# A change to a kernel

A Trainium2 kernel in raw Bass. Each change is traced through the code before it is run; then its result is given, and at the end why.

## The inputs

From the reference program:

~~~python
D_MODEL = 1024
BATCH = 1
SEQ = 256
DEPTH = 2
CHUNK = 64
Q_BLOCK = 128
EPS = 1e-6
A_HEADS = 8
A_HEAD_DIM = 64
A_WIDTH = A_HEADS * A_HEAD_DIM
KV_LATENT = 128
IDX_HEADS = 8
IDX_DIM = 64
TOPK_MAX = 256
B_WIDTH = D_MODEL - A_WIDTH
B_GROUPS = 4
B_GROUP_DIM = B_WIDTH // B_GROUPS
SGU_CHUNK = 128
POOL_WINDOWS = (2, 4, 8, 16)
C_GROUPS = len(POOL_WINDOWS)
C_GROUP_DIM = D_MODEL // C_GROUPS
N_GROUPS = 4
EXPERTS_PER_GROUP = 8
N_EXPERTS = N_GROUPS * EXPERTS_PER_GROUP
TOP_K_IN_GROUP = 2
D_EXPERT = 256
IN_SIZES = (A_WIDTH, KV_LATENT, IDX_HEADS * IDX_DIM, IDX_DIM, IDX_HEADS, B_WIDTH, B_WIDTH)
D_IN = sum(IN_SIZES)
IN_OFFSETS = tuple(int(o) for o in np.cumsum(IN_SIZES)[:-1])
N_EVEN = (DEPTH + 1) // 2
N_ODD = DEPTH // 2
kernel_name = "hybrid_dsa_sgu_pool_hmoe_trunk"
_drawn_inputs = setup_inputs
def setup_inputs(seed: int = 0) -> dict:
    key = jax.random.key(seed)
    ks = iter(jax.random.split(key, 32))
    f32 = jnp.float32
    D = D_MODEL
    def nrm(shape, scale):
        return jax.random.normal(next(ks), shape, f32) * scale
    def gain(shape):
        return 1.0 + 0.02 * jax.random.normal(next(ks), shape, f32)
    return {
        "x": nrm((BATCH, SEQ, D), 1.0),
        "c": nrm((BATCH, D), 1.0),
        "w_mod": nrm((DEPTH, D, 6 * D), 0.5 * D ** -0.5),
        "b_mod": nrm((DEPTH, 6 * D), 0.02),
        "norm_mix": gain((DEPTH, D)),
        "norm_ffn": gain((DEPTH, D)),
        "w_in": nrm((N_EVEN, D, D_IN), D ** -0.5),
        "kv_norm": gain((N_EVEN, KV_LATENT)),
        "w_kv_up": nrm((N_EVEN, KV_LATENT, 2 * A_HEAD_DIM), KV_LATENT ** -0.5),
        "sgu_norm": gain((N_EVEN, B_WIDTH)),
        "w_s": nrm((N_EVEN, B_GROUPS, SGU_CHUNK, SGU_CHUNK), SGU_CHUNK ** -0.5),
        "b_s": gain((N_EVEN, B_GROUPS, SGU_CHUNK)),
        "w_o": nrm((N_EVEN, D, D), D ** -0.5),
        "w_pool": nrm((N_ODD, C_GROUPS, C_GROUP_DIM, C_GROUP_DIM), C_GROUP_DIM ** -0.5),
        "pool_scale": gain((N_ODD, D)),
        "w_gr": nrm((DEPTH, D, N_GROUPS), D ** -0.5),
        "b_gr": nrm((DEPTH, N_GROUPS), 0.01),
        "w_er": nrm((DEPTH, D, N_EXPERTS), D ** -0.5),
        "b_er": nrm((DEPTH, N_EXPERTS), 0.01),
        "w_gate": nrm((DEPTH, N_EXPERTS, D, D_EXPERT), D ** -0.5),
        "w_up": nrm((DEPTH, N_EXPERTS, D, D_EXPERT), D ** -0.5),
        "w_down": nrm((DEPTH, N_EXPERTS, D_EXPERT, D), D_EXPERT ** -0.5),
        "norm_out": gain((D,)),
    }
def setup_inputs(seed=0):
    import zlib
    import numpy as np
    out = dict(_drawn_inputs(seed))
    spreads = {}
    factors = {'norm_mix': 3.066,
     'norm_ffn': 4.151,
     'kv_norm': 8.0,
     'sgu_norm': 8.0,
     'b_s': 7.337,
     'pool_scale': 5.902,
     'b_gr': 5.43,
     'b_er': 6.461,
     'norm_out': 2.812}
    for name, (base, spread) in spreads.items():
        noise = np.random.default_rng([zlib.crc32(name.encode()), seed]).standard_normal(out[name].shape)
        drawn = base * np.exp(spread * noise) if base else spread * noise
        out[name] = __import__('jax').numpy.asarray(drawn.astype(out[name].dtype))
    for name, factor in factors.items():
        out[name] = (out[name] * factor).astype(out[name].dtype)
    return out
~~~

## The kernel

This version passes the check below. Parts that the changes do not touch are left out, as marked.

~~~python
from contextlib import ExitStack
import concourse.bass as bass
from concourse import mybir
F32 = mybir.dt.float32
F32R = mybir.dt.float32r
I32 = mybir.dt.int32
ALU = mybir.AluOpType
ACT = mybir.ActivationFunctionType
AX = mybir.AxisListType.X
P = 128
EPS = 1e-6
CHUNK = 64
GELU_A, GELU_C = 0.044715, 0.7978845608028654
# ... lines 14 to 16 left out
def trunk(nc, x, c, w_mod, b_mod, norm_mix, norm_ffn, w_in, kv_norm, w_kv_up, sgu_norm, w_s, b_s, w_o,
          w_pool, pool_scale, w_gr, b_gr, w_er, b_er, w_gate, w_up, w_down, norm_out, out):
    T, D = x.shape[1:]
    L, NE, _, FE = w_gate.shape
    NG = w_gr.shape[2]
    EG = NE // NG
    TT, KT, FT = T // P, D // P, FE // P
    H, HD = 8, 64
    LAT = kv_norm.shape[1]
    HALF = 512
    SLOTS = 2 * T
    WIN = 64
# ... lines 29 to 33 left out
    RCOLS = NG + NE
    assert (T, D, L, NE, FE, NG, LAT, BW) == (256, 1024, 2, 32, 256, 4, 128, 512)
    with ExitStack() as ctx:
# ... lines 37 to 54 left out
        ident = sb("ident", [P, P])
        ones = sb("ones", [P, P])
        before = sb("before", [P, P])
# ... lines 58 to 69 left out
        stat = sb("stat", [P, 32])
# ... lines 71 to 79 left out
        rt = sb("rt", [P, 728])
# ... lines 81 to 94 left out
        gtmp, usq = scratch[:, 2048:3072].rearrange("p (t d) -> p t d", t=2), scratch[:, 3072:4096].rearrange("p (t d) -> p t d", t=4)
        qiT, qT, uT = ar(0, 1024, t=4), ar(2048, 1024, t=4), ar(3072, 1024, t=4)
        pT0, pT1 = ar(0, 1024), ar(0, 2048, s=2)
        vtk = ar(4096, 1024, t=2)
# ... lines 99 to 102 left out
        ws_raw = ar(3072, 512, g=4)
        score, keep, dist = ar(8192, 512, t=2), ar(8704, 512, t=2), ar(9216, 512, t=2)
        bsb, wsT = ar(9728, 512, g=4), ar(10240, 512, g=4)
        kiT, kT, v2 = ar(10752, 256), ar(11008, 256), ar(11264, 256, t=2)
        xnf = xn[:, :, :].rearrange("p a b -> p (a b)")
        catT = xnf.rearrange("p (k t) -> p k t", k=8)
# ... lines 109 to 126 left out
        bank = [ctx.enter_context(nc.psum_tensor(f"bank{i}", [P, 512], F32)) for i in range(8)]
# ... lines 128 to 192 left out
        def free_banks(eng, vec):
# ... lines 194 to 198 left out
            if columns_past and columns.index(columns_past[-1]) < 2:
                eng.wait_ge(S["col_turned"], columns.index(columns_past[-1]) + 1)
            elif columns_past:
                eng.wait_ge(S["col_kept"], columns.index(columns_past[-1]) - 1)
# ... lines 203 to 213 stand in the diff
            row_done row_kept band_ready x_scaled out_dve out_stored scale_ready dve_own pool_own""".split()
        S = {n: sem(n) for n in names}
        chunk_in = [sem(f"chunk_in{i}") for i in range(CH + 4)]
# ... lines 217 to 237 left out
        EARLY, SMALL, LATE = 5, 3, 5 + 4 * L
        block = ctx.enter_context(nc.Block())
        @block.sync
        def _(sp):
# ... lines 242 to 275 left out
            for n in range(FIRST - 1):
                slot_freed(sp, n)
                if slot_of(n) in (ARENA_A, ARENA_B) or plan[n] == m5b:
                    sp.wait_ge(S["p_turned"], 6)
                    sp.wait_ge(S["bT_ready"], 1)
                    sp.wait_ge(S["pv_done"], 4)
# ... lines 282 to 352 left out
        def _(pool):
            own = 0
            def done(ins):
                nonlocal own
                own += 1
                ins.then_inc(S["pool_own"], 1)
                pool.wait_ge(S["pool_own"], own)
            done(pool.memset(ident[:], 0.0))
            done(pool.affine_select(out=ident[:], in_=ident[:], compare_op=ALU.not_equal, fill=1.0, base=0,
# ... lines 362 to 368 left out
            pool.sem_inc(S["consts"], 1)
            def power(n):
                pool.wait_ge(S["mean_sq"], n + 1)
                pool.tensor_tensor(stat[:, 4:6], stat[:, 2:4], mhalf[:], ALU.pow).then_inc(S["inv_rms"], 1)
# ... lines 373 to 380 left out
            pool.tensor_tensor(join[:], ident[:, 0:RCOLS], ident[:, HD:HD + RCOLS], ALU.add)
# ... lines 382 to 384 left out
                                    pattern=[[1, P]], channel_multiplier=-1))
            done(pool.iota(slot_no[:], [[1, SLOTS]], base=0, channel_multiplier=0, allow_small_or_imprecise_dtypes=True))
# ... lines 387 to 392 stand in the diff
            pool.memset(win_i[0:1, PASSES * NE:PASSES * NE + 2], 0)
            done(pool.iota(eid_i[:], [[0, PASSES], [1, NE]], base=0, channel_multiplier=0))
            pool.sem_inc(S["consts"], 1)
            pool.wait_ge(chunk_in[slot_of(3)], arrivals(3))
            for dst, src in ((kvg[:], kv_norm[0].rearrange("(p o) -> p o", o=1)),
                             (wkv[:, 0, :], w_kv_up[0]),
                             (ws_raw, w_s[0].rearrange("g i j -> i g j"))):
                pool.dma_start(dst, src, allow_slow_non_contiguous=True).then_inc(S["small_in"], 16)
            pool.wait_ge(S["kv_ms"], 1)
            pool.tensor_tensor(stat[:, 10:12], stat[:, 8:10], mhalf[:], ALU.pow).then_inc(S["kv_inv"], 1)
# ... lines 403 to 416 left out
            pool.tensor_tensor(stat[:, 18:20], stat[:, 16:18], mhalf[:], ALU.pow).then_inc(S["ln_inv"], 1)
            inner, first = band[:, :, 0:EDGE], band[:, :, EDGE:EDGE + REACH]
            done(pool.memset(first, 1.0))
            for g in range(4):
# ... lines 421 to 429 left out
                pool.tensor_tensor(inner[:, g, :], inner[:, g, :], ident[:, 0:EDGE], ALU.subtract)
                done(pool.tensor_tensor(first[:, g, 0:P], first[:, g, 0:P], ident[:], ALU.subtract))
# ... lines 432 to 435 left out
            for t in range(TT):
                pool.wait_ge(S["mean_sq"], 5 + t)
                pool.tensor_tensor(stat[:, 4 + t:5 + t], stat[:, 2 + t:3 + t], mhalf[:, 0:1], ALU.pow).then_inc(S["inv_rms"], 1)
        @block.tensor
        def _(pe):
# ... lines 441 to 451 left out
            def vector(vec, parts=(0, 1)):
                for part in parts:
# ... lines 454 to 460 left out
                    if vec in GATE:
                        for half in range(2):
                            at = slice(half * HALF, (half + 1) * HALF)
# ... lines 464 to 484 left out
            def reduce(vec):
                pe.wait_ge(S["dve_used"], by_dve.index(halves(vec)[1]) + 1)
                shared = halves(vec)[0] in by_pe
                if not shared:
                    free_banks(pe, vec)
                if vec in GATE:
                    for half in range(2):
                        pe.matmul(bank[banks_of(vec)[half]][:, :], ones[:], vec_sum[vec][:, half * HALF:(half + 1) * HALF], start=True, stop=True
                                  ).then_inc(S["gate_done"], 1)
                else:
                    for q in range(4):
                        ins = pe.matmul(quadrant(vec, q), ones[:, 0:32], by_quadrant(vec_sum[vec], q, vec in NATURAL), start=not shared, stop=True)
                    ins.then_inc(S["reduced"], 1)
            def gate(vec, half):
                at = slice(half * HALF, (half + 1) * HALF)
# ... lines 500 to 521 left out
            def turn_raw(l, tiles=range(TT)):
                for t in tiles:
                    pe.wait_ge(S["x_ready"], 2 * TT * l + t + 1)
                    for kk in range(4):
                        for k in (2 * kk, 2 * kk + 1):
                            a = (k % 2) * T + t * P
                            ins = pe.transpose(bank[2 + kk][:, a:a + P], turned(x_res, t, k, False), ident[:])
# ... lines 529 to 533 left out
            def turn_keys():
                pe.wait_ge(S["kv_ready"], 1)
                for t in range(TT):
                    pe.transpose(bank[5][:, t * P:(t + 1) * P], kidup[:, t, :], ident[:])
                for t in range(TT):
                    ins = pe.transpose(bank[5][:, T + t * P:T + (t + 1) * P], kvn[:, t, :], ident[:])
                ins.then_inc(S["kt_turned"], 1)
            def by_channel(key, banks, first_done, before_second):
                w = arrived(key)
                for m in range(4):
                    if m == 2:
                        pe.wait_ge(*before_second)
                    for k in range(KT):
                        ins = pe.matmul(bank[banks[m // 2]][:, (m % 2) * T:(m % 2 + 1) * T], w[:, k, m * P:(m + 1) * P],
                                        hT[:, k, :], start=(k == 0), stop=(k == KT - 1))
                    if m == 1:
                        ins.then_inc(first_done, 1)
                        if key == ("in", "qi"):
                            turn_keys()
                ins.then_inc(S["chunk_done"], 1)
            pe.wait_ge(S["consts"], 1)
# ... lines 555 to 558 left out
            for q in range(4):
                ins = pe.matmul(bank[7][32 * q:32 * q + 32, 0:KT * 32].rearrange("p (k i) -> p k i", k=KT),
                                ident[:, GAIN_ROW:GAIN_ROW + 1].to_broadcast([P, 32]), by_quadrant(rows[:, :], q, True),
                                start=True, stop=True)
            ins.then_inc(S["gain_row"], 1)
# ... lines 564 to 571 left out
            by_channel(("in", "qi"), (6, 7), S["qi_done"], (S["gain_ready"], 1))
            def head_units(pairs, lhs, rhs, banks, done, consumed):
                for n in pairs:
# ... lines 575 to 578 left out
                    for i in range(per):
                        for u in (2 * n, 2 * n + 1):
                            r, k = divmod(unit_places(u)[1][i], 4)
                            r *= HD
                            ins = pe.matmul(bank[banks[u % 4]][:, i * span:(i + 1) * span],
                                            lhs[r:r + HD, k, t * P:(t + 1) * P], rhs[r:r + HD, 0:span],
# ... lines 585 to 590 stand in the diff
            units = qiT, kiT, (3, 4, 6, 5), S["score_done"], S["score_relu"]
# ... lines 592 to 605 stand in the diff
            for t in range(TT):
                ins = pe.matmul(bank[2][:, T + t * P:T + (t + 1) * P], kvnT[:, t * P:(t + 1) * P], wkv[:, 2, :],
                                start=True, stop=True)
# ... lines 609 to 619 left out
            def project_u(i):
                w = arrived(("in", "u"))
                pe.wait_ge(S["att_shift"], 6)
# ... lines 623 to 627 left out
            def turn_p(v):
                pe.wait_ge(S["att_ready"], v + 1)
                if v >= 2:
                    pe.wait_ge(S["pT_ready"], v - 1)
                if v < 2:
                    pe.wait_ge(S["att_shift"], 4 + v)
                b = bank[(5, 6)[v % 2]]
                places = unit_places(v)[1]
                for i in range(4):
                    src = att0[:, places[i], :] if v < 2 else att1[:, places[i % 2], (i // 2) * P:(i // 2 + 1) * P]
                    ins = pe.transpose(b[:, i * P:(i + 1) * P], src, ident[:])
                ins.then_inc(S["p_turned"], 1)
            def values(t):
                for b in range(2):
# ... lines 642 to 644 left out
                    ins.then_inc(S["pv_done"], 1)
            att = qT, kT, (6, 7, 2, 5), S["att_done"], S["att_shift"]
# ... lines 647 to 653 left out
            pe.wait_ge(S["v_kept"], 2)
            pe.wait_ge(S["pT_ready"], 2)
            values(0)
# ... lines 657 to 666 stand in the diff
                    ins = pe.matmul(bank[3 + g // 2][:, a:a + P], vtk[:, t, g * P:(g + 1) * P], wsT[:, g, :],
                                    start=True, stop=True)
            ins.then_inc(S["sgu_done"], 1)
            turn_p(4)
            turn_p(5)
            project_u(1)
# ... lines 673 to 688 stand in the diff
                    if part == 1:
                        ins.then_inc(S["mix_done"] if t == 0 else S["chunk_done"], 1)
            def norm_out_row(half, to):
                pe.matmul(to[:, :], ident[:, OUT_ROW:OUT_ROW + 1].to_broadcast([P, P]), rows[:, half * HALF:(half + 1) * HALF],
                          start=True, stop=True).then_inc(S["row_done"], 1)
            def rows_of(pair, b):
                for r, v in enumerate(pair):
                    for t in range(TT):
                        ins = pe.matmul(bank[b][:, r * T + t * P:r * T + (t + 1) * P], v[:, t:t + 1].to_broadcast([P, P]), ident[:],
                                        start=True, stop=True)
                ins.then_inc(S["rows_turned"], 1)
            def route(l):
# ... lines 701 to 708 left out
                def raw_logits():
                    for n, k in enumerate(by_arrival):
                        hT_ready(2 * l + 2, k)
                        at = (l * KT + k) * RCOLS
                        ins = pe.matmul(bank[6][HD * (n % 2):HD * (n % 2) + HD, 0:T], wroute_room[:, at:at + HD], hT[:, k, :],
# ... lines 714 to 893 left out
        def _(act):
            def parts(vec):
                act.wait_ge(S["chunk_done"], chunk_no["mod", 2 * mods.index(vec) + 1] + 1)
                for half in range(2):
                    act.copy(gates[:, GATE[vec], half * HALF:(half + 1) * HALF], bank[half][:, :]).then_inc(S["mod_split"], 1)
            def keep_gate(vec):
                for half in range(2):
                    act.wait_ge(S["gate_done"], 2 * gated.index(vec) + half + 1)
                    act.copy(gates[:, GATE[vec], half * HALF:(half + 1) * HALF], bank[banks_of(vec)[half]][:, :]).then_inc(S["mod_kept"], 1)
            def keep_column(vec):
                if vec in reduced:
                    act.wait_ge(S["reduced"], reduced.index(vec) + 1)
                else:
                    act.wait_ge(S["chunk_done"], chunk_no["mod", 2 * mods.index(vec) + 1] + 1)
                act.copy(blocks(stage_of(vec), vec), by_block(bank[banks_of(vec)[0]][:, 0:KT * 32], vec)).then_inc(S["col_kept"], 1)
            def squares(n):
                for half in range(2):
                    for t in range(TT):
# ... lines 912 to 915 left out
                        at = slice(half * HALF, (half + 1) * HALF)
                        act.activation(ar((9216 if n else 0) + t * D + half * HALF, HALF), x_res[:, t, at], ACT.Square,
                                       accum_out=stat[:, 20 + 2 * half + t:21 + 2 * half + t]).then_inc(S["square_sum"], 1)
            def modulated(n, l, which, dst, shifted=True):
# ... lines 920 to 923 left out
                for k in range(4):
                    act.wait_ge(S["xT_done"], 4 * n + k // 2 + 1)
                    src, a = bank[(POOLED[k // 2] if n == 2 else 2 + k // 2)][:, (k % 2) * T:(k % 2 + 1) * T], ab[:, l, which, k:k + 1]
                    if shifted:
                        ins = act.activation(dst[:, k, :], src, ACT.Identity, scale=a, bias=ab[:, l, which + 1, k:k + 1])
                    else:
                        ins = act.activation(dst[:, k, :], src, ACT.Identity, scale=a)
                    ins.then_inc(S["hT_act"], 1)
            act.wait_ge(S["c_in"], 16)
            act.activation(cs[:, 1, :], cs[:, 0, :], ACT.Tanh, scale=0.5).then_inc(S["c_tanh"], 1)
# ... lines 934 to 936 left out
            for vec in ((0, 3), (0, 5)):
                act.activation(vec_sum[vec], rows[:, :], ACT.Identity, scale=ident[:, BIAS_ROW[vec]:BIAS_ROW[vec] + 1]
                               ).then_inc(S["bias_kept"], 1)
            flat = lambda v: v.rearrange("p a b -> p (a b)")
            act.wait_ge(S["chunk_done"], chunk_no["in", "kv"] + 1)
            for t in range(TT):
                ins = act.activation(kvn[:, t, :], bank[0][:, t * 200:t * 200 + LAT], ACT.Square, accum_out=stat[:, 6 + t:7 + t])
            ins.then_inc(S["kv_sq"], 1)
            act.wait_ge(S["small_in"], 16 * SMALL)
            for w in range(2):
                for i in range(2):
                    ins = act.copy(wkv[:, 1 + w, i * HD:(i + 1) * HD], wkv[:, 0, w * HD:(w + 1) * HD])
            ins.then_inc(S["wkv_ready"], 1)
            for i, ready in enumerate((S["qi_done"], None)):
                if ready is not None:
                    act.wait_ge(ready, 1)
# ... lines 953 to 966 stand in the diff
                    act.wait_ge(S["q_done"], 1)
                else:
                    act.wait_ge(S["chunk_done"], chunk_no["in", "q"] + 1)
                act.copy(flat(qT[:, 2 * i:2 * i + 2, :]), bank[b][:, :]).then_inc(S["q_kept"], 1)
            act.wait_ge(S["kup_done"], 1)
            act.copy(arena[:, 11008:11520], bank[2][:, :]).then_inc(S["kup_kept"], 1)
            def keep_v(t):
                if t == 0:
                    act.wait_ge(S["v_done"], 1)
# ... lines 976 to 989 stand in the diff
                for h in heads:
                    a = att0[:, h, :] if t == 0 else att1[:, h, :]
                    ins = act.activation(a, a, ACT.Exp, scale=HD ** -0.5, bias=amax[:, t, h:h + 1], accum_out=asum[:, t, h:h + 1])
                ins.then_inc(S["att_exp"], 1)
            def keep_p(v):
                act.wait_ge(S["p_turned"], v + 1)
                if v == 2:
                    act.wait_ge(S["pv_done"], 2)
                b = bank[(5, 6)[v % 2]]
                if v < 2:
                    act.copy(pT0[:, v * 512:(v + 1) * 512], b[:, :]).then_inc(S["pT_ready"], 1)
                else:
# ... lines 1002 to 1014 stand in the diff
            def keep_row(half, source):
                act.wait_ge(S["row_done"], 1 + half)
                act.copy(gates[:, 0, half * HALF:(half + 1) * HALF], source[:, :]).then_inc(S["row_kept"], 1)
            def route(l):
                if l == 0:
                    keep_column((0, 4)), keep_column((0, 3))
                squares(2 * l + 1)
                if l == 1:
                    keep_column((1, 3))
# ... lines 1024 to 1027 left out
                for t in range(TT):
                    act.activation(xn_parts[:, 0, t], x_res[:, t, :], ACT.Identity, scale=stat[:, 4 + t:5 + t]
                                   ).then_inc(S["xn_part1"], 1)
                    if t == 0:
                        act.wait_ge(S["lg_done"], 2 * l + 1)
                        act.copy(raw_lg[l], bank[6][:, 0:T]).then_inc(S["xn_part1"], 1)
# ... lines 1034 to 1037 left out
                if l == 0:
                    keep_column((1, 1)), keep_column((1, 4))
                else:
                    parts((1, 5)), keep_row(0, bank[0]), keep_row(1, bank[1])
            def experts(l):
                e = E[l]
                def window(p, b):
                    for h in range(2):
# ... lines 1046 to 1048 left out
                        ins = act.copy(xw[:, b, h], xgT[:, :, bass.ds(start, WIN)])
                    ins.then_inc(e["xw_ready"], 1)
                def tanh(p):
# ... lines 1052 to 1054 left out
                    act.activation(th, bank[2][:, 0:FE], ACT.Tanh, scale=0.5).then_inc(e["gu_tanh"], 1)
                def keep_act(p, b):
                    act.wait_ge(e["act_turned"], p + 1)
                    act.copy(flat(actT[b]), bank[3][:, 0:FT * P]).then_inc(e["actT_ready"], 1)
                def high_y(p, b):
                    if not isinstance(p, int) or p >= 2:
                        act.wait_ge(e["comb_done"], p - 1)
                    for n in range(2):
                        at = slice(n * HALF, (n + 1) * HALF)
                        act.wait_ge(e["y_kept"], p * 2 + (n + 1))
                        act.copy(xn_parts[:, 0, b, at], y_s[:, b, at]).then_inc(e["y_hi"], 1)
# ... lines 1066 to 1079 left out
                def gathered(k):
                    act.wait_ge(S["xg_done"], KT * l + k + 1)
                    act.activation(xgT[:, k, 0:SLOTS], gather_bank(k)[:, :], ACT.Identity,
                                   scale=ab[:, l, 2, k:k + 1], bias=ab[:, l, 3, k:k + 1]).then_inc(S["xg_act"], 1)
                for part, ready in enumerate((S["xw_half"], e["xw_ready"])):
                    at = slice(4 * part, 4 * part + 4)
# ... lines 1086 to 1089 left out
                    act.wait_ge(S["xg_act"], 4 * l + 2 * part + 2)
                    act.wait_ge(S["xg_dve"], 4 * l + 2 * part + 2)
# ... lines 1092 to 1110 left out
            act.activation(xn[:, 0, :], xn[:, 0, :], ACT.Identity, scale=stat[:, 4:5]).then_inc(S["x_scaled"], 1)
        @block.vector
        def _(dve):
            own = 0
            def done(ins):
                nonlocal own
                own += 1
                ins.then_inc(S["dve_own"], 1)
                dve.wait_ge(S["dve_own"], own)
            tt, ts, stt = dve.tensor_tensor, dve.tensor_scalar, dve.scalar_tensor_tensor
            def mean_square(n):
# ... lines 1122 to 1124 left out
                stt(stat[:, 2:4], stat[:, 22:24], 1.0 / D, stat[:, 0:2], ALU.mult, ALU.add).then_inc(S["mean_sq"], 1)
# ... lines 1126 to 1131 left out
            def turned_column(vec, v):
                c, to = columns.index(vec), rt[:, v * KT * 32:(v + 1) * KT * 32]
                if c < 2:
                    dve.wait_ge(S["chunk_done"], chunk_no[halves(vec)[1]] + 1)
                    dve.tensor_copy(blocks(stage[:, 2 + c, :], vec), by_block(bank[banks_of(vec)[0]][:, 0:KT * 32], vec)
                                    ).then_inc(S["col_turned"], 1)
                    dve.wait_ge(S["col_turned"], c + 1)
# ... lines 1139 to 1189 left out
            def residual(gate, n, b, tmp, ready, value):
                t, at = n % 2, slice(n // 2 * HALF, (n // 2 + 1) * HALF)
                dve.wait_ge(ready, value)
                y = tmp[:, t * HALF:(t + 1) * HALF]
                done(tt(y, bank[b][:, :], gates[:, gate, at], ALU.mult))
                ins = tt(x_res[:, t, at], x_res[:, t, at], y, ALU.add)
# ... lines 1196 to 1199 left out
            done(stt(cs[:, 1, :], cs[:, 1, :], 1.0, cs[:, 0, :], ALU.add, ALU.mult))
            ts(cs[:, 2, :], cs[:, 1, :], 0.5, None, ALU.mult).then_inc(S["csb_ready"], 1)
# ... lines 1202 to 1205 left out
            dve.wait_ge(S["gain_row"], 1)
            turned = rt[:, 0:KT * 32]
            dve.transpose(turned, bank[7][:, 0:KT * 32]).then_inc(S["gain_ready"], 1)
            dve.wait_ge(S["gain_ready"], 1)
            done(dve.tensor_copy(gain_col[:, 3, :], turned.rearrange("p (k i) -> p k i", k=KT)[:, :, 0]))
            dve.wait_ge(S["kv_sq"], 1)
            ts(stat[:, 8:10], stat[:, 6:8], 1.0 / LAT, EPS, ALU.mult, ALU.add).then_inc(S["kv_ms"], 1)
            for t in range(TT):
                a = t * 200 + LAT
                dve.tensor_copy(kidup[:, t, :].rearrange("p (r d) -> p r d", r=2),
                                bank[0][:, a:a + HD].unsqueeze(1).to_broadcast([P, 2, HD]))
                ts(w8[:, t, :], bank[0][:, a + HD:a + HD + H], H ** -0.5, None, ALU.mult)
            dve.wait_ge(S["kv_inv"], 1)
            for t in range(TT):
                ins = ts(kvn[:, t, :], bank[0][:, t * 200:t * 200 + LAT], stat[:, 10 + t:11 + t], None, ALU.mult)
            ins.then_inc(S["kv_ready"], 1)
            accumulate((0, 2), 0)
            dve.wait_ge(S["small_in"], 16 * SMALL)
            dve.wait_ge(S["kt_turned"], 1)
            dve.tensor_copy(kiT, bank[5][:, 0:T]).then_inc(S["kiT_ready"], 1)
            ts(kvnT, bank[5][:, T:2 * T], kvg[:, 0:1], None, ALU.mult).then_inc(S["kvnT_ready"], 1)
            accumulate((0, 2), 1)
            dve.wait_ge(S["kv_ready"], 1)
            for u in range(6):
# ... lines 1230 to 1232 left out
                for i, h in enumerate(heads):
                    r = relu[:, u % 2, i * span:(i + 1) * span]
                    s, w = score[:, t, 0:span], w8[:, t, head_at(h):head_at(h) + 1]
                    if h == 0:
                        ins = ts(s, r, w, None, ALU.mult)
                    else:
                        ins = stt(s, r, w, s, ALU.mult, ALU.add)
                    if i < per - 1:
                        done(ins)
                ins.then_inc(S["score_added"], 1)
                dve.wait_ge(S["score_added"], u + 1)
# ... lines 1244 to 1251 stand in the diff
                for r in range(TOPK // 8):
# ... lines 1253 to 1264 stand in the diff
                dve.wait_ge(S["v_tanh"], 1)
                done(stt(flat(vtk), flat(gtmp), 1.0, flat(vtk), ALU.add, ALU.mult))
                for t in range(TT):
                    done(dve.bn_stats(rt[:, 660 + 6 * t:666 + 6 * t], vtk[:, t, :]))
                    done(dve.bn_aggr(rt[:, 680 + 2 * t:682 + 2 * t], rt[:, 660 + 6 * t:666 + 6 * t]))
                    ins = ts(stat[:, 16 + t:17 + t], rt[:, 681 + 2 * t:682 + 2 * t], 0.25, EPS, ALU.mult, ALU.add)
# ... lines 1271 to 1280 stand in the diff
                span, b = (P, T)[t], bank[(6, 7, 2, 5)[u % 4]]
                views = [(att0 if t == 0 else att1)[:, h, 0:span] for h in heads]
                for i, (h, a) in enumerate(zip(heads, views)):
                    slope = 2.0 ** (-8.0 * (head_at(h) + 1) / H)
                    ins = stt(a, dist[:, t, 0:span], -slope * HD ** 0.5, b[:, i * span:(i + 1) * span], ALU.mult, ALU.add)
                done(ins)
                for h, a in zip(heads, views):
                    ins = dve.tensor_tensor_reduce(a, a, keep[:, t, 0:span], 1.0, NEVER, ALU.add, ALU.max, amax[:, t, h:h + 1])
                done(ins)
                m = amax[:, t, heads[0]:heads[-1] + 1]
                ts(m, m, -HD ** -0.5, None, ALU.mult).then_inc(S["att_shift"], 1)
            def divide(u):
                dve.wait_ge(S["att_exp"], u + 1)
                t, heads = unit_places(u)
                s = asum[:, t, heads[0]:heads[-1] + 1]
                done(dve.reciprocal(s, s))
                for h in heads:
# ... lines 1298 to 1310 stand in the diff
            for g in range(4):
                src = bank[3 + g // 2][:, (g % 2) * T:(g % 2 + 1) * T].rearrange("p (n i) -> p n i", n=2)
                ins = stt(catT[:, 4 + g, :].rearrange("p (n i) -> p n i", n=2), src, sgug[:, g:g + 1],
                          bsb[:, g, :].unsqueeze(1).to_broadcast([P, 2, P]), ALU.mult, ALU.add)
            ins.then_inc(S["sgu_kept"], 1)
# ... lines 1316 to 1322 stand in the diff
            dve.wait_ge(S["sgu_kept"], 1)
            stt(catT[:, 4:8, :], catT[:, 4:8, :], 0.5, uT, ALU.mult, ALU.mult).then_inc(S["bT_ready"], 1)
# ... lines 1325 to 1334 left out
            def first_max(oh, src, mx, eq, n):
                done(dve.tensor_reduce(mx, src, AX, ALU.max))
                wide = mx.unsqueeze(2).to_broadcast([P, TT, n])
                done(tt(eq, src, wide, ALU.is_equal))
                done(tt(eq, eq, rank[:, 8 - n:8].unsqueeze(1).to_broadcast([P, TT, n]), ALU.mult))
                done(dve.tensor_reduce(rt_m, eq, AX, ALU.max))
                done(tt(oh, eq, rt_m.unsqueeze(2).to_broadcast([P, TT, n]), ALU.is_equal))
            def route(l):
# ... lines 1343 to 1347 left out
                def low_parts(t):
                    dve.wait_ge(S["inv_rms"], 2 * l + 2)
                    dve.wait_ge(S["xn_part1"], 3 * l + 2 * t + 1)
                    stt(xn_parts[:, 1, t], x_res[:, t, :], stat[:, 4 + t:5 + t], xn_parts[:, 0, t].bitcast(F32), ALU.mult, ALU.subtract
# ... lines 1352 to 1355 left out
                done(tt(shift_lg, bank[(0, 7)[l]][:, 0:RCOLS], shift_lg, ALU.add))
                dve.wait_ge(S["lg_done"], 2 * l + 2)
                lg = v3(0, RCOLS)
                for t in range(TT):
                    ins = stt(lg[:, t, :], bank[6][:, T + t * 64:T + t * 64 + RCOLS], stat[:, 4 + t:5 + t], shift_lg, ALU.mult, ALU.add)
                done(ins)
                ohg, gmax, pg = v3(94, NG), rt[:, 72:74], rt[:, 92:94]
                first_max(ohg, lg[:, :, 0:NG], gmax, v3(102, NG), NG)
                tt(v3(74, NG), lg[:, :, 0:NG], gmax.unsqueeze(2).to_broadcast([P, TT, NG]), ALU.subtract).then_inc(S["g_shift"], 1)
                el = rt[:, 112:176].rearrange("p (t g e) -> p t g e", t=TT, g=NG)
                for t in range(TT):
                    ins = tt(el[:, t], lg[:, t, NG:RCOLS].rearrange("p (g e) -> p g e", g=NG),
# ... lines 1368 to 1371 left out
                oh1, oh2, e2, m1, m2 = v3(194, EG), v3(244, EG), v3(226, EG), rt[:, 192:194], rt[:, 242:244]
                first_max(oh1, eg, m1, v3(210, EG), EG)
                done(stt(e2, oh1, FAR, eg, ALU.mult, ALU.add))
                first_max(oh2, e2, m2, v3(210, EG), EG)
                tt(rt_dd, m2, m1, ALU.subtract).then_inc(S["e_pair_in"], 1)
# ... lines 1377 to 1381 left out
                tt(asg[:], asg1, asg2, ALU.add).then_inc(S["asg_ready"], 1)
# ... lines 1383 to 1395 left out
                for t in range(TT):
                    s1, s2 = slot[0][:, t:t + 1], slot[1][:, t:t + 1]
                    done(ts(pick[:, t, :], slot_no[:], s2, None, ALU.is_equal))
                    stt(sel[:, t, :], slot_no[:], s1, pick[:, t, :], ALU.is_equal, ALU.add).then_inc(S["sel_ready"], 1)
# ... lines 1400 to 1403 left out
                for h in range(2):
                    at = slice(h * WIN, (h + 1) * WIN)
# ... lines 1406 to 1417 left out
                ts(grp_i[0:1, l:l + 1], shifts[0:1, 0:1], NE / XS / WIN, None, ALU.mult).then_inc(S["win_ready"], 1)
# ... lines 1419 to 1435 left out
            def positions():
# ... lines 1437 to 1440 left out
                for q in range(PASSES):
                    at = slice(q * NE // 2, (q + 1) * NE // 2)
                    ins = ts(pos_in[:, at], pos_cnt, pos_row[:, q:q + 1], None, ALU.is_gt)
                done(ins)
                for q in range(PASSES):
                    at = slice(q * NE // 2, (q + 1) * NE // 2)
                    ins = stt(pos[:, at], pos_off, pos_row[:, q:q + 1], pos_in[:, at], ALU.add, ALU.mult)
                done(ins)
            def experts(l):
                e = E[l]
                def silu_mul(p):
                    dve.wait_ge(e["gu_tanh"], p + 1)
                    stt(gl, th, 1.0, bank[2][:, 0:FE], ALU.add, ALU.mult).then_inc(e["gl_ready"], 1)
# ... lines 1454 to 1459 left out
                def places(p, b):
# ... lines 1461 to 1466 left out
                    ts(hot, by_token[:, 0, :], pos_now, None, ALU.is_equal).then_inc(e["places_step"], 1)
                    dve.wait_ge(e["places_step"], p * 2 + 2)
                    stt(sel[:, b, 0:T], by_token[:, 1, :], pos_now, hot, ALU.is_equal, ALU.add).then_inc(e["sel_kept"], 1)
                    dve.tensor_tensor_reduce(gate_a, gate_a, gate_b, 1.0, 0.0, ALU.add, ALU.max, slot_gate[:, b:b + 1]
                                             ).then_inc(e["slot_gate"], 1)
                def keep_y(p, b):
# ... lines 1473 to 1475 left out
                    for n in range(2):
                        at = slice(n * HALF, (n + 1) * HALF)
# ... lines 1478 to 1480 left out
                    for n in range(2):
                        at = slice(n * HALF, (n + 1) * HALF)
# ... lines 1483 to 1485 left out
                def group(i):
                    for b in range(2):
# ... lines 1488 to 1492 left out
                        if n == 1:
                            dve.wait_ge(S["rows_turned"], 2 * l + 2)
                            dve.tensor_copy(flat(by_token[:, 2:4, :]), bank[6][:, :]).then_inc(S["rows_dve"], 1)
# ... lines 1496 to 1513 left out
            def combined(l):
                for i in range(4):
                    t, at = i % 2, slice((i // 2) * HALF, (i // 2 + 1) * HALF)
# ... lines 1517 to 1525 left out
            for half in range(2):
                at = slice(half * HALF, (half + 1) * HALF)
                tt(gates[:, 2, at], bank[half][:, :], rows[:, at], ALU.mult).then_inc(S["mod_split"], 1)
# ... lines 1529 to 1538 left out
            for t in range(TT):
                at = slice(t * HALF, (t + 1) * HALF)
                tt(xn[:, 0, at], x_res[:, 0, at], gates[:, 0, at], ALU.mult).then_inc(S["x_scaled"], 1)
                dve.wait_ge(S["square_sum"], 2 * TT * 4 + TT + t + 1)
                stt(stat[:, 2 + t:3 + t], stat[:, 22 + t:23 + t], 1.0 / D, stat[:, t:t + 1], ALU.mult, ALU.add).then_inc(S["mean_sq"], 1)
            dve.wait_ge(S["inv_rms"], 6)
            stt(xn[:, 1, :], x_res[:, 1, :], stat[:, 5:6], gates[:, 0, :], ALU.mult, ALU.mult).then_inc(S["out_dve"], 1)
# ... lines 1546 to 1561 left out
~~~

## The check

Each version is built for the chip and then run in the instruction-level simulator with its race detector on. The run must end, and the outputs must be finite and agree with the reference within bounds. A version can fail by a data race, a semaphore race, a deadlock, NaN or inf, wrong values, a read of memory that it has not written, or a refusal by the build. The simulator fills memory that was never written with NaN and refuses most reads of bytes that still belong to an earlier tile.

## Change 1, to the kernel above

~~~diff
--- before.py
+++ after.py
@@ -203,11 +203,11 @@
         names = """c_in x_in early_in small_in late_in fold_done consts c_tanh csb_ready
             chunk_done bias_kept dve_used reduced xn_part1 xn_part2 wpool_in mod_split gate_done mod_kept col_turned col_kept ab_ready
             square_sum mean_sq inv_rms xn_ready xT_done hT_act hT_dve x_half x_ready
-            ws_turned wsT_copied wsT_ready gain_row gain_ready
+            ws_turned wsT_copied gain_row gain_ready
             qi_done qi_kept kv_sq kv_ms kv_inv wkv_ready kv_ready kt_turned kiT_ready kvnT_ready
             kup_done kup_kept q_done q_kept v_done v_kept v_poly v_tanh ln_ms ln_inv vln_ready
             u_done u_kept u_poly u_tanh u_ready score_done score_relu score_added
-            att_done att_shift att_exp att_ready p_turned pT_ready pv_done cat_act cat_dve
+            att_done att_shift att_exp att_ready p_turned pT_ready pv_done cat_act ln_bias
             mix_done sgu_done sgu_kept bT_ready
             lg_done g_shift e_group e_pair_in e_pair asg_ready tot_done tot_ready off_done
             slot_ready sel_ready rows_turned rows_act rows_dve xg_done xg_act xg_dve xw_half win_ready
@@ -387,6 +387,10 @@
             for t in range(TT):
                 done(pool.iota(dist[:, t, :], [[-1, T]], base=t * P, channel_multiplier=1,
                                allow_small_or_imprecise_dtypes=True))
+            pool.tensor_scalar(keep, dist, -1.0, 0.0, ALU.mult, ALU.max)
+            done(pool.tensor_scalar(dist, dist, 0.0, None, ALU.max))
+            done(pool.tensor_tensor(dist, dist, keep, ALU.add))
+            done(pool.memset(wsT[CHUNK:P, :, 0:CHUNK], 0.0))
             done(pool.iota(rank[:], [[-1, 8]], base=8, channel_multiplier=0, allow_small_or_imprecise_dtypes=True))
             done(pool.iota(lane[:], [[0, 1]], base=0, channel_multiplier=1, allow_small_or_imprecise_dtypes=True))
             done(pool.tensor_scalar(lane[WIN:P, :], lane[WIN:P, :], -float(WIN), None, ALU.add))
@@ -585,6 +589,12 @@
                                             start=True, stop=True)
                             if i == per - 1:
                                 ins.then_inc(done, 1)
+            pe.wait_ge(S["small_in"], 16 * SMALL)
+            pe.wait_ge(S["consts"], 2)
+            pe.wait_ge(S["col_turned"], 2)
+            for g in range(4):
+                ins = pe.transpose(bank[1][:, g * P:(g + 1) * P], ws_raw[:, g, :], ident[:])
+            ins.then_inc(S["ws_turned"], 1)
             pe.wait_ge(S["kiT_ready"], 1)
             pe.wait_ge(S["qi_kept"], 2)
             pe.wait_ge(S["kvnT_ready"], 1)
@@ -592,14 +602,10 @@
             head_units((0, 1), *units)
             vector((1, 0), (0,))
             head_units((2,), *units)
-            pe.wait_ge(S["small_in"], 16 * SMALL)
-            pe.wait_ge(S["consts"], 2)
-            for g in range(4):
-                ins = pe.transpose(bank[7][:, g * P:(g + 1) * P], ws_raw[:, g, :], ident[:])
-            ins.then_inc(S["ws_turned"], 1)
             pe.wait_ge(S["score_relu"], 4)
             reduce((0, 2))
-            by_channel(("in", "q"), (1, 7), S["q_done"], (S["wsT_copied"], 1))
+            pe.wait_ge(S["wsT_copied"], 1)
+            by_channel(("in", "q"), (1, 7), S["q_done"], (S["qi_kept"], 2))
             pe.wait_ge(S["mod_kept"], 2)
             pe.wait_ge(S["wkv_ready"], 1)
             pe.matmul(bank[2][:, 0:T], wkv[:, 1, :], kvnT, start=True, stop=True)
@@ -657,10 +663,8 @@
             project_u(0)
             turn_p(2)
             turn_p(3)
-            pe.wait_ge(S["cat_act"], 1)
-            pe.wait_ge(S["cat_dve"], 1)
+            pe.wait_ge(S["cat_act"], 2)
             pe.wait_ge(S["vln_ready"], 1)
-            pe.wait_ge(S["wsT_ready"], 1)
             for t in range(TT):
                 for g in range(4):
                     a = (g % 2) * T + t * P
@@ -673,16 +677,16 @@
             pe.wait_ge(S["sgu_kept"], 1)
             pe.wait_ge(S["pT_ready"], 6)
             values(1)
-            pe.wait_ge(S["cat_act"], 2)
-            pe.wait_ge(S["cat_dve"], 2)
+            reduce((0, 4))
+            pe.wait_ge(S["cat_act"], 4)
             pe.wait_ge(S["u_kept"], 2)
             for half in range(2):
                 w = arrived(("out", half))
                 for part, t in ((0, 0), (0, 1), (1, 0), (1, 1)) if half == 0 else ((0, 0), (1, 0), (0, 1), (1, 1)):
                     if half == 0 and (part, t) == (1, 0):
                         pe.wait_ge(S["bT_ready"], 1)
-                    if half == 1 and (part, t) == (0, 1):
-                        reduce((0, 4)), reduce((0, 3))
+                    if half == 1 and (part, t) == (0, 0):
+                        reduce((0, 3))
                     for k in range(4 * part, 4 * part + 4):
                         ins = pe.matmul(bank[(3, 4, 6, 7)[2 * half + t]][:, :], catT[:, k, t * P:(t + 1) * P], w[:, k, :],
                                         start=(k == 0), stop=(k == KT - 1))
@@ -953,14 +957,17 @@
                 else:
                     act.wait_ge(S["chunk_done"], chunk_no["in", "qi"] + 1)
                 act.copy(flat(qiT[:, 2 * i:2 * i + 2, :]), bank[6 + i][:, :]).then_inc(S["qi_kept"], 1)
+            act.wait_ge(S["ws_turned"], 1)
+            act.wait_ge(S["consts"], 2)
+            turned_ws = bank[1][:, :].rearrange("p (g i) -> p g i", g=4)
+            act.copy(wsT[0:CHUNK], turned_ws[0:CHUNK])
+            act.copy(wsT[CHUNK:P, :, CHUNK:P], turned_ws[CHUNK:P, :, CHUNK:P]).then_inc(S["wsT_copied"], 1)
             for u in range(6):
                 act.wait_ge(S["score_done"], u + 1)
                 if u >= 2:
                     act.wait_ge(S["score_added"], u - 1)
                 act.activation(relu[:, u % 2, :], bank[(3, 4, 6, 5)[u % 4]][:, :], ACT.Relu, scale=HD ** -0.5
                                ).then_inc(S["score_relu"], 1)
-            act.wait_ge(S["ws_turned"], 1)
-            act.copy(flat(wsT), bank[7][:, :]).then_inc(S["wsT_copied"], 1)
             keep_gate((0, 2))
             for i, b in enumerate((1, 7)):
                 if i == 0:
@@ -976,14 +983,14 @@
                 else:
                     act.wait_ge(S["chunk_done"], chunk_no["in", "v"] + 1)
                 act.copy(vtk[:, t, :], bank[3 + t][:, :])
-                act.activation(gtmp[:, t, :], bank[3 + t][:, :], ACT.Square).then_inc(S["v_kept"], 1)
+                act.activation(gtmp[:, t, :], bank[3 + t][:, :], ACT.Square, scale=GELU_A ** 0.5).then_inc(S["v_kept"], 1)
             def keep_u(i):
                 if i == 0:
                     act.wait_ge(S["u_done"], 1)
                 else:
                     act.wait_ge(S["chunk_done"], chunk_no["in", "u"] + 1)
                 act.copy(flat(uT[:, 2 * i:2 * i + 2, :]), bank[(7, 2)[i]][:, :])
-                act.activation(flat(usq[:, 2 * i:2 * i + 2, :]), bank[(7, 2)[i]][:, :], ACT.Square).then_inc(S["u_kept"], 1)
+                act.activation(flat(usq[:, 2 * i:2 * i + 2, :]), bank[(7, 2)[i]][:, :], ACT.Square, scale=GELU_A ** 0.5).then_inc(S["u_kept"], 1)
             def exps(u):
                 act.wait_ge(S["att_shift"], u + 1)
                 t, heads = unit_places(u)
@@ -1002,13 +1009,20 @@
                     a = unit_places(v)[1][0] * P
                     act.copy(pT1[:, :, a:a + 2 * P], b[:, :].rearrange("p (s q) -> p s q", s=2)).then_inc(S["pT_ready"], 1)
             def keep_heads(t):
-                act.wait_ge(S["pv_done"], 2 * t + 1)
-                act.copy(catT[0:HD, 0:4, t * P:(t + 1) * P], bank[3][0:HD, :].rearrange("p (k q) -> p k q", k=4)
-                         ).then_inc(S["cat_act"], 1)
+                act.wait_ge(S["pv_done"], 2 * t + 2)
+                for b in range(2):
+                    at = slice(b * HD, (b + 1) * HD)
+                    act.copy(catT[at, 0:4, t * P:(t + 1) * P], bank[3 + b][at, :].rearrange("p (k q) -> p k q", k=4)
+                             ).then_inc(S["cat_act"], 1)
             exps(0), exps(1), exps(2), exps(3), keep_v(0), exps(4), exps(5), keep_v(1), keep_p(0), keep_p(1)
             act.wait_ge(S["v_poly"], 1)
             act.activation(flat(gtmp), flat(gtmp), ACT.Tanh, scale=GELU_C).then_inc(S["v_tanh"], 1)
-            keep_heads(0), keep_column((1, 0)), keep_u(0), keep_p(2), keep_p(3), keep_p(4), keep_p(5), keep_u(1)
+            keep_heads(0), keep_column((1, 0))
+            act.wait_ge(S["ln_bias"], 1)
+            for t in range(TT):
+                ins = act.activation(vtk[:, t, :], vtk[:, t, :], ACT.Identity, scale=stat[:, 18 + t:19 + t], bias=stat[:, 16 + t:17 + t])
+            ins.then_inc(S["vln_ready"], 1)
+            keep_u(0), keep_p(2), keep_p(3), keep_p(4), keep_p(5), keep_u(1)
             keep_heads(1)
             act.wait_ge(S["u_poly"], 1)
             act.activation(flat(usq), flat(usq), ACT.Tanh, scale=GELU_C).then_inc(S["u_tanh"], 1)
@@ -1244,8 +1258,7 @@
             for t in range(TT):
                 done(dve.memset(score[0:CHUNK, t, (t + 1) * P - CHUNK:(t + 1) * P], NEVER))
             def gelu_poly(sq, v, after):
-                done(ts(sq, sq, GELU_A, 1.0, ALU.mult, ALU.add))
-                tt(sq, sq, v, ALU.mult).then_inc(after, 1)
+                stt(sq, sq, 1.0, v, ALU.add, ALU.mult).then_inc(after, 1)
             flat = lambda v: v.rearrange("p a b -> p (a b)")
             def select(t):
                 s = score[:, t, 0:(t + 1) * P]
@@ -1253,12 +1266,9 @@
                     done(dve.max(best[:], s))
                     done(dve.match_replace(s, best[:], s, TAKEN))
                 done(ts(keep[:, t, 0:(t + 1) * P], s, TAKEN, FAR, ALU.not_equal, ALU.mult))
+            dve.wait_ge(S["consts"], 2)
             select(0)
             select(1)
-            dve.wait_ge(S["wsT_copied"], 1)
-            dve.memset(wsT[CHUNK:P, :, 0:CHUNK], 0.0).then_inc(S["wsT_ready"], 1)
-            dve.wait_ge(S["consts"], 2)
-            done(stt(flat(dist), flat(dist), -1.0, flat(dist), ALU.mult, ALU.max))
             def gelu_v():
                 dve.wait_ge(S["v_kept"], 2)
                 gelu_poly(flat(gtmp), flat(vtk), S["v_poly"])
@@ -1271,10 +1281,8 @@
                 ins.then_inc(S["ln_ms"], 1)
                 dve.wait_ge(S["ln_inv"], 1)
                 done(ts(stat[:, 18:20], stat[:, 18:20], 0.5, None, ALU.mult))
-                for t in range(TT):
-                    ins = ts(vtk[:, t, :], vtk[:, t, :], rt[:, 680 + 2 * t:681 + 2 * t], stat[:, 18 + t:19 + t],
-                             ALU.subtract, ALU.mult)
-                ins.then_inc(S["vln_ready"], 1)
+                means = rt[:, 680:684].rearrange("p (t n) -> p n t", t=TT)[:, 0]
+                stt(stat[:, 16:18], means, -1.0, stat[:, 18:20], ALU.mult, ALU.mult).then_inc(S["ln_bias"], 1)
             def shift(u):
                 dve.wait_ge(S["att_done"], u + 1)
                 t, heads = unit_places(u)
@@ -1298,13 +1306,8 @@
                     a = (att0 if t == 0 else att1)[:, h, 0:(P, T)[t]]
                     ins = ts(a, a, asum[:, t, h:h + 1], None, ALU.mult)
                 ins.then_inc(S["att_ready"], 1)
-            def keep_heads(t):
-                dve.wait_ge(S["pv_done"], 2 * t + 2)
-                dve.tensor_copy(catT[HD:P, 0:4, t * P:(t + 1) * P], bank[4][HD:P, :].rearrange("p (k q) -> p k q", k=4)
-                                ).then_inc(S["cat_dve"], 1)
             shift(0), shift(1), shift(2), shift(3), divide(0), divide(1), shift(4), shift(5), divide(2), divide(3), divide(4), divide(5)
             gelu_v()
-            keep_heads(0)
             accumulate((0, 4), 1)
             dve.wait_ge(S["late_in"], 16 * LATE)
             dve.wait_ge(S["sgu_done"], 1)
@@ -1316,7 +1319,6 @@
             accumulate((0, 3), 0)
             dve.wait_ge(S["u_kept"], 2)
             gelu_poly(flat(usq), flat(uT), S["u_poly"])
-            keep_heads(1)
             dve.wait_ge(S["u_tanh"], 1)
             stt(flat(uT), flat(usq), 1.0, flat(uT), ALU.add, ALU.mult).then_inc(S["u_ready"], 1)
             dve.wait_ge(S["u_ready"], 1)
~~~

### Trace

1. Hunks in order.
   - Names: drops `wsT_ready` and `cat_dve`, adds `ln_bias`.
   - Pool: forms |dist| through `keep` and memsets `wsT[CHUNK:P, :, 0:CHUNK]`, before `consts` 2.
   - PE: the four `ws_raw` transposes move before the score units, into bank 1 instead of bank 7. The q projection waits `wsT_copied` before bank 1 and `qi_kept` 2 before bank 7.
   - PE: the SGU matmuls wait `cat_act` 2 and `vln_ready`. `reduce((0, 4))` moves ahead of the `cat_act` 4 and `u_kept` 2 waits. `reduce((0, 3))` moves to the start of half 1.
   - ACT: copies `wsT` in two pieces, squares with a scale, keeps both head halves (banks 3 and 4), and applies the layer-norm affine to `vtk`.
   - DVE: one-step GELU polynomial, `consts` wait before `select`, bias into `stat[:, 16:18]`, and no `keep_heads`.

2. Pool distance. For p=0, j=5, t=0, `dist` = -5. `keep` = max(5, 0) = 5, `dist` = max(-5, 0) = 0, sum 5. For p=9, j=2, `keep` = max(-7, 0) = 0, `dist` = 7, sum 7. For t=1, p=127, j=0 the value is 255. All are absolute values, as the removed `stt` gave. The first instruction carries no increment. The second works on the same partitions on the same engine, so on the chip each core keeps its own order, and the wait on its completion stands before the sum. The Trainium skill's GPSIMD page warns only of partitions that a different core wrote; here every element stays in its own partition.

3. Does early use of `keep` (arena 8704-9215) race with DVE? `select` writes `keep` by `ts(keep...)`, and `dve.wait_ge(S["consts"], 2)` now stands before `select(0)`. The later `dist` reads in `shift` sit behind the same wait. Memory is [P, 2, 256] on both sides. Other early tenants of 8704 or 10240 would be in lines left out. The printed first square pass uses 0-2047, and arena chunk slots wait for `p_turned` 6, `bT_ready` and `pv_done` 4.

4. `wsT` (10240-10751). Pool zeroes rows 64-127, columns 0-63 of each group. ACT writes rows 0-63 whole and rows 64-127, columns 64-127. These are disjoint and cover everything. PE reads `wsT` after its own waits on `consts` 2 and `wsT_copied` 1. ACT's first copy has no increment, but the second follows it on a strict FIFO engine and carries `wsT_copied`. So `wsT_ready` is not missed.

5. Is bank 1 free for the early transposes? The old q projection wrote bank 1 after the score units, with (1,0) already partly accumulated and unread until `keep_column((1, 0))`; so (1,0) is not in bank 1. Earlier columns 0 and 1 leave by `turned_column`, which increments `col_turned`, and PE waits `col_turned` 2. That wait cannot hang: qi needs the modulated hT, which needs those columns. `small_in` 48 is issued by Pool after `consts` 2, and the kvnT path already needed it.

6. Bank 1 then bank 7. ACT: qi copies (`qi_kept` 2), wait `ws_turned`, two copies, `wsT_copied`, then the relus. PE: transposes, score units, `wsT_copied`, q into bank 1. At m == 2 bank 7 still held qi's second half, and `qi_kept` 2 covers it. `ws_turned` precedes the score units on PE, so ACT's stall before relu 0 closes without a cycle. `uT` overlaps `ws_raw` at 3072, but it is written only after the u projection, far behind the transposes on PE.

7. GELU. Square with scale sqrt(0.044715) gives A·v². `(sq + 1) * v` is v + A·v³, as before. Both callers, v and u, got the scale. Legal in place on DVE.

8. Layer norm. `means` takes `rt[:, 680:684]` as (t n), n = 0: columns 680 and 682, which are the `bn_aggr` means. `stat[:, 16:18]` was read by Pool's pow, completed by `ln_inv`, before being overwritten. `stat[:, 18:20]` is halved under `done`. The result v·s − mean·s equals the removed subtract-multiply. ACT waits `ln_bias`, which is behind the `done` on the last `vtk` write, and PE waits `vln_ready`.

9. Could ACT's new position for the affine hang? ACT: `keep_heads(0)` (`pv_done` 2), `keep_column((1, 0))`, `ln_bias`. DVE reaches `ln_bias` after `v_tanh`, which ACT issues earlier, and `ln_inv` from Pool. PE must issue the rest of `vector` for (1, 0), after its printed part `(0,)`, before the SGU block. The old order already had `turn_p(4)`, right after the SGU block, wait `pT_ready` 3, which ACT gives only after that column; the SGU block and what follows up to `turn_p(4)` print no `vector`. So that part of `vector` lies earlier. PE's `turn_p(2)` and `turn_p(3)` need `pT_ready` 1 and 2, from before the tanh.

10. Heads. `values(0)` raises `pv_done` to 2 and `values(1)` to 4; `keep_heads` waits 2 and 4. `cat_act` counts 2 then 4, matching PE's waits. Bank 3 supplies partitions 0-63 and bank 4 supplies 64-127, the same split as before. Banks 3 and 4 are overwritten by SGU only after both copies, and by the output projection after `cat_act` 4.

11. `reduce((0, 4))` moves before `u_kept` 2. `dve_used` for it comes from `accumulate((0, 4), 1)`, which DVE issues before `sgu_kept`, and PE has already waited `sgu_kept`; no hang. Which bank does it write? Bank 2 still holds u's second half, read by `keep_u(1)`, and only `pT_ready` 6 has been met. If (0,4) used bank 2 that would be a race. `banks_of` is left out. Bank 0 is the bank left for (1,0) while units use 3, 4, 6, 5, q uses 1, 7, and kup uses 2. Columns with their own `free_banks` waits on `col_kept` fit banks 0 or 1. Nothing printed puts (0,4) in bank 2.

12. `reduce((0, 3))` now precedes `mix_done` 2 (half 1, t=0). It would hang if DVE's `accumulate((0, 3), 1)` followed the residual waiting on that count. Those DVE lines are left out. `accumulate((0, 3), 0)` sits before the u polynomial, so the second one plausibly follows soon, before residual 2. The output chunk of half 1 is not released by its first token tile, so the chunk's arrival is not newly blocked. If (0,3) shares a bank with (0,4), ACT's `keep_column((0, 4))` comes in `route(0)` after the u tanh and needs only the issued reduce.

13. Weighing. Arithmetic, counts and operand rules close. What is left is possible, not shown: bank choice of (0,4), and the DVE order around (0,3). The riskiest new access is the bank 1 transpose, closed by `pe.wait_ge(S["col_turned"], 2)` before and `pe.wait_ge(S["wsT_copied"], 1)` after. The forecast is a pass.

Verdict before the run: it passes the check (chance of passing: 77 in 100).

### Result

The version passed the check. It also gave the right result on a Trainium2 chip.

## Why change 1 passed

A near version failed with a data race:

~~~text
RaceCondition: Serialization hazard (Pool instruction with Q7 core 0 writing SBUF partitions 64-79 then Pool instruction with Q7 core 4 writing SBUF partitions 64-79): the earlier instruction is Pool instruction #32 and engine Pool is only synchronized with Pool instructions through #31 when the current instruction issues; two Q7 cores both reading, or both writing, the same 16 SBUF partitions at the same time can corrupt data and hang the Pool engine (seen on trn2 hardware). Make the Pool engine wait for the earlier instruction's completion before it issues the current one.
Earlier instruction:
[cut]
~~~

From that version to this one:

~~~diff
--- before.py
+++ after.py
@@ -391,5 +391,5 @@
             done(pool.tensor_scalar(dist, dist, 0.0, None, ALU.max))
             done(pool.tensor_tensor(dist, dist, keep, ALU.add))
-            pool.memset(wsT[CHUNK:P, :, 0:CHUNK], 0.0)
+            done(pool.memset(wsT[CHUNK:P, :, 0:CHUNK], 0.0))
             done(pool.iota(rank[:], [[-1, 8]], base=8, channel_multiplier=0, allow_small_or_imprecise_dtypes=True))
             done(pool.iota(lane[:], [[0, 1]], base=0, channel_multiplier=1, allow_small_or_imprecise_dtypes=True))
~~~

The version holds because, at the new Pool lines, each Pool write to shared partitions completes before an instruction that splits the cores differently. The easiest place to break is the new `done(pool.memset(wsT[CHUNK:P, :, 0:CHUNK], 0.0))`. Its operand starts at partition 64, and Q7 cores are counted from the operand's start, so core 0 writes partitions 64-79. The next Pool instruction is the iota on `rank[:]`, which starts at partition 0, so there core 4 writes 64-79.

The tensors differ, but the message's rule concerns two cores both reading, or both writing, the same 16 partitions at once, and it names no tensor or byte. `done` adds an increment of `pool_own` and a wait for the new total, so Pool issues the iota only after the memset has completed.

The near version differs only in lacking that `done`. Its message reports core 0 and then core 4 writing 64-79, with Pool synchronized only through #31, one short of #32. The names are cut, but the added `done` waits for the memset alone and removes the fault, so the memset is #32. The `rank` iota is the next Pool instruction in the code, and it fits the later one. The three distance instructions before it all start at partition 0; the first, without `done`, therefore shares its core map with the second, and the others are waited for.

The rule comes from the message. The GPSIMD page states the related stale-read hazard and the same cure, a wait on the producer's completion.

The trace in hindsight. The forecast was right. The decisive risk was not reached: step 4 checked which bytes of `wsT` are written and `consts` 2, but not the memset's start partition 64 or its `done`, and step 13 ranked the bank 1 transpose as riskiest. Step 2 used the same-core argument for the two full-height distance operations but did not carry it to the memset. Steps 5, 11 and 12 rested on left-out lines: the banks of the columns, `free_banks`, and where DVE issues `accumulate((0, 3), 1)`. The simulator pass settles that none of these raced or hung in the run; it does not reveal which bank (0,4) uses.

To carry over. When a Pool instruction on an operand starting at partition 64 is added beside ones starting at 0, work out which Q7 core serves each 16 partitions in both, and check that Pool waits for the earlier one's completion even when the tensors are different.
